# A change to a kernel

A Trainium2 kernel in raw Bass. Each change is traced through the code before it is run; then its result is given, and at the end why.

## The inputs

From the reference program:

~~~python
D_MODEL = 1024
BATCH = 1
SEQ = 512
DEPTH = 1
DEC_BATCH = 1
DEC_SEQ = 64
PAST_LEN = 512
CHUNK = 64
N_META = 16
QBLOCK = 128
EPS = 1e-6
D_SSM = 2 * D_MODEL
SSM_HEAD_DIM = 64
SSM_HEADS = D_SSM // SSM_HEAD_DIM
SSM_GROUPS = 8
SSM_HPG = SSM_HEADS // SSM_GROUPS
D_STATE = 128
CONV_W = 4
D_CONV = D_SSM + 2 * SSM_GROUPS * D_STATE
ATTN_HEADS = 16
ATTN_HEAD_DIM = 64
D_ATTN = ATTN_HEADS * ATTN_HEAD_DIM
D_FF = 2816
OFF_XBC = D_SSM
OFF_DT = OFF_XBC + D_CONV
OFF_Q = OFF_DT + SSM_HEADS
OFF_K = OFF_Q + D_ATTN
OFF_V = OFF_K + D_ATTN
OFF_F = OFF_V + D_ATTN
OFF_GS = OFF_F + ATTN_HEADS
OFF_GA = OFF_GS + D_MODEL
D_IN_PROJ = OFF_GA + D_MODEL
kernel_name = 'fox_ssd_gated_hybrid_stream'
~~~

The reference program's inputs, by name, type and shape:

~~~text
x_prompt: float32 [1, 512, 1024]
x_sample: float32 [1, 64, 1024]
cache_k: float32 [1, 1, 512, 16, 64]
cache_v: float32 [1, 1, 512, 16, 64]
cache_logf: float32 [1, 1, 512, 16]
state_ssm: float32 [1, 1, 32, 64, 128]
state_conv: float32 [1, 1, 3, 4096]
meta_tokens: float32 [16, 1024]
norm_ffn1: float32 [1, 1024]
ffn1_w_in: float32 [1, 1024, 5632]
ffn1_w_out: float32 [1, 2816, 1024]
norm_mix: float32 [1, 1024]
w_in: float32 [1, 1024, 11312]
conv_w: float32 [1, 4, 4096]
conv_b: float32 [1, 4096]
dt_bias: float32 [1, 32]
a_log: float32 [1, 32]
d_skip: float32 [1, 32]
f_bias: float32 [1, 16]
ssm_norm: float32 [1, 2048]
w_br_ssm: float32 [1, 2048, 1024]
w_br_attn: float32 [1, 1024, 1024]
w_out: float32 [1, 1024, 1024]
norm_ffn2: float32 [1, 1024]
ffn2_w_in: float32 [1, 1024, 5632]
ffn2_w_out: float32 [1, 2816, 1024]
norm_final: float32 [1024]
~~~

## The kernel

This version passes the check below. Parts that the changes do not touch are left out, as marked.

~~~python
from contextlib import ExitStack, contextmanager
import concourse.bass as bass
from concourse import mybir
F32 = mybir.dt.float32
F32R = mybir.dt.float32r
BF16 = mybir.dt.bfloat16
ALU = mybir.AluOpType
ACT = mybir.ActivationFunctionType
AX = mybir.AxisListType
P = 128
D = 1024
SAMPLE = 64
# ... lines 13 to 15 left out
TOK = SAMPLE + PROMPT
PAST = 512
KT = D // P
# ... lines 19 to 38 left out
TILES = 5
ROWS = [128, 128, 128, 128, TOK - 512]
HALF = TOK // 2
BANK = 512
# ... lines 43 to 55 left out
class Count:
    def __init__(self, start=0):
        self.n, self.i, self.per = start, None, 0
    def __call__(self, more=0):
        v = self.n + more
        return v if self.i is None or self.per == 0 else self.i * self.per + v
# ... lines 62 to 75 left out
class Duo:
    def __init__(self, ffn, q, into, part, n, fast, d, i, c):
        self.ffn, self.q, self.into, self.part, self.n, self.fast = ffn, q, into, part, n, fast
# ... lines 79 to 82 left out
        first = (PLAIN_IN[ffn] - 1 - q) % 2 == 0
        self.at = (2048 if first else 0) if into else (2560 if n % 2 else 0)
def duos_of(ffn):
    d, i, c, out = (FF_TILES - PLAIN_IN[0]) * ffn, FF_TILES * ffn, 0, []
    for part, (_, nt) in enumerate(PARTS):
        for into, count in ((True, nt), (False, 4)):
            for n in range(count):
                fast = into and len(out) >= PLAIN_IN[ffn]
                out.append(Duo(ffn, len(out), into, part, n, fast, d, i, c))
# ... lines 92 to 119 left out
JOBS = 4 * TILES
STAGES = JOBS + 2
def pieces(duos, ahead=0):
    return [("lin", n, t, ahead, ()) for n in duos for t in range(OUTS[MID[n]])]
def flat(steps):
    for step in steps:
        if step[0] == "lin":
            yield from (inner for _, inner in step[4])
        yield step
QUARTERS = {1: [(0, 0), (0, 2), (0, 3), (0, 5)], 2: [(0, 2), (0, 5), (1, 0), (1, 2)], TILES: [(0, 2), (1, 2), (2, 2), (3, 2)]}
def with_splits(steps):
    out = []
    for step in steps:
        if step[0] == "lin":
            n, t = step[1:3]
            quarters = tuple((3 * k + 2, ("split", n, c, t)) for c, (at, k) in enumerate(QUARTERS[OUTS[MID[n]]]) if at == t)
            step = step[:4] + (tuple(sorted(quarters + step[4], key=lambda inner: inner[0])), )
        out.append(step)
    return out
def conv_steps(g, j, ahead, at):
    kinds = [("tap0",), ("tap", 1), ("tap", 2), ("tap", 3), ("tanh",), ("conv",)]
    return tuple((pos, (kind[0], g, j, ahead) + kind[1:]) for pos, kind in zip(at, kinds))
SPREAD = (8, 13, 19, None, None, None)
NEXT = (None, None, None, 1, 3, 7)
def some(steps):
    return tuple(step for step in steps if step[0] is not None)
def first_pieces(ahead, within=lambda n, t: ()):
# ... lines 147 to 150 left out
    for piece in pieces([0, 1, 2], ahead):
        n, t = piece[1:3]
        inner = tuple(sorted(within(n, t) + conv.get((n, t), ()), key=lambda x: x[0]))
        order.append(piece[:4] + (inner,))
    return with_splits(order)
def ssd_window(duos, g):
    before = {6: [("rows", 1, 0)] * (g == 0)}
    within = {
        0: some(conv_steps(g, 2, 0, (None, None, None, 1, 3, 6)) + conv_steps(g, 3, 0, (7, 10, 14, 18, 22, None))) + ((20, ("prep", g)),),
        1: some(conv_steps(g, 3, 0, (None,) * 5 + (6,))) + ((12, ("cst", g)), ),
        2: ((6, ("s1", g, 0)), (16, ("s1b", g, 0))),
        3: ((0, ("s1", g, 1)), (3, ("s2", g, 0)), (16, ("s1b", g, 1))),
        4: ((0, ("s1", g, 2)), (2, ("s2q", g, 0)), (3, ("s2", g, 1)), (16, ("s1b", g, 2)), (23, ("s2q", g, 1))),
        5: ((0, ("s1", g, 3)), (1, ("s2", g, 2)), (7, ("s1b", g, 3)), (9, ("s1", g, 4)), (9, ("s2q", g, 2)), (10, ("s2", g, 3)),
            (16, ("s1b", g, 4)), (19, ("s2q", g, 3)), (20, ("s2", g, 4))),
        6: ((7, ("s2q", g, 4)), (18, ("s3a", g))),
        7: ((2, ("s3b", g)), (15, ("s3", g)), (22, ("s4", g))),
        8: ((14, ("fetch",)),) * (g == 1),
    }
    if g == 0:
        within[6] += conv_steps(1, 0, 0, (9, 11, 13, 16, 18, 20))
        within[7] += conv_steps(1, 1, 0, (6, 10, 12, 14, 16, 20))
        within[8] += some(conv_steps(1, 2, 0, (6, 10, 16, None, None, None)))
    order = []
    for at, piece in enumerate(pieces(duos)):
        inner = tuple(sorted(within.get(at, ()), key=lambda x: x[0]))
        order += before.get(at, []) + [piece[:4] + (inner,)]
    return with_splits(order)
def heads_window():
    half = 0
# ... lines 181 to 187 stand in the diff
    taken[2, 1] += ((20, ("leave",)), )
    order = first_pieces(1, lambda n, t: taken.get((n, t), ()))
    at = [step[1:3] for step in order].index((0, 2))
    return [("rows", 0, 1)] + order[:at] + [("cache",)] + order[at:]
def gates_window():
    order, half = [], 0
    for at, piece in enumerate(pieces(range(DUOS, DUOS + GATE_DUOS))):
        inner = []
# ... lines 196 to 202 stand in the diff
        elif at == 2 * GATE_DUOS - 3:
            inner = [(11, ("stage", 1))]
        elif at == 2 * GATE_DUOS - 1:
            inner = [(5 + 2 * k, ("oa", k)) for k in range(KT)]
        if at == 1:
            order.append(("cache",))
        if at == 6:
            order.append(("stage", 0))
        order.append(piece[:4] + (tuple(inner),))
    assert half == 2 * STAGES
    return with_splits(order)
OPENING = {(0, 0): ((14, ("rsrow",)),),
           (0, 1): ((0, ("norm", 0)), (12, ("norm", 1))),
           (0, 2): ((0, ("norm", 2)),),
           (0, 3): ((0, ("norm", 3)), (12, ("norm", 4))),
           (0, 4): ((0, ("norm", 5)), (12, ("norm", 6))),
           (1, 0): ((0, ("norm", 7)), (2, ("norm", 8)), (4, ("t1",)), (8, ("t1a",)), (10, ("t2",)), (12, ("t2b",)), (18, ("t2a",)),
                    (20, ("clf",))),
           (1, 1): ((2, ("t3",)), (16, ("t4",)), (22, ("t_out",)), (23, ("rows", 0, 0)))}
FIRST_STEPS = first_pieces(0, lambda n, t: OPENING.get((n, t), ()))
SSD_STEPS = ssd_window([3, 4, 5], 0) + ssd_window([6, 7, 8, 9], 1)
LOOP_STEPS = SSD_STEPS + heads_window()
LAST_STEPS = SSD_STEPS + gates_window()
BY_DVE, BY_ACT = (0, 1, 2, 4, 6), (3, 5, 7)
def shared(n, c):
    return MID[n] == "q1" and c % 2 == 0
def split_cols(n):
    return P if n + 1 < DUOS and MID[n + 1] in ("q0", "q1") else 256
def lin_bank(n, t, first=False):
    if first and n == 0:
        return (3, 2, 0, 1, 0)[t]
    return 3 if n == t == 0 else 2 * ((OUT_AT[n] + t) % 2)
def freed(i, n, t):
    return i * MID_OUTS + (KT + 1 + OUT_AT[n] + t + 1)
def conv_in(i, g, j):
    return freed(i, 3 * g + 1 + j // 2, j % 2)
def conv_tile(i, g, j):
    return i * 4 + (2 * g + j) if j < 2 else i * 2 + (2 * KT + (j - 2) * GROUPS + g)
def job(n):
    return n // 5, (0, 4, 3, 2, 1)[n % 5]
def score_span(t):
    before = PAST if t == 0 else t * P - SAMPLE
    return before, before + ROWS[t]
def key_blocks(t):
    return TILES if t == 0 else t + 1
def fox_ssd_hybrid_kernel(nc, x_prompt, x_sample, cache_k, cache_v, cache_logf, state_ssm, state_conv,
# ... lines 249 to 254 left out
    with ctx:
        def sb(name, shape, dt=F32, scope=ctx):
            return scope.enter_context(nc.sbuf_tensor(name, shape, dt))
        def sem(name):
            return ctx.enter_context(nc.semaphore(name))
        def both(name, shape, scope=ctx):
            with ExitStack() as brief:
                plain = sb(name + "_plain", shape, F32, brief)
            return sb(name, shape, F32R, scope), plain
# ... lines 264 to 274 left out
        ident = sb("ident", [P, P])
        ones = sb("ones", [P, P])
# ... lines 277 to 286 left out
        ps = ctx.enter_context(nc.psum_tensor("ps", [P, 8 * BANK], F32))
        passed, met = sem("passed"), sem("met")
        def bank(b, n, rows=P, at=0):
            return ps[0:rows, b * BANK + at:b * BANK + at + n]
        def halves(b, rows=P, half=HALF):
            return ps[0:rows, b * BANK:(b + 2) * BANK].rearrange("p (a n) -> p a n", a=2)[:, :, 0:half]
        def spare(b, half):
            return ps[:, b * BANK:(b + 4) * BANK].rearrange("p (a n) -> p a n", a=4)[:, :, half:half + half // 2]
# ... lines 295 to 300 left out
        with ExitStack() as s:
            half = HALF
            F1 = {"half": HALF, "tok": TOK}
            F1["h"] = sb("h1", [P, KT, TOK], F32, s)
            F1["hh"], F1["hhf"] = both("hh1", [P, 6, TOK], s)
            F1["hl"] = sb("hl1", [P, 6, TOK], F32R, s)
            F1["sums"] = sb("sums1", [P, 3, 512], F32, s)
            sb("act_behind_z", [P, 1384], F32, s)
            F1["act"] = sb("act1", [P, 2, TOK], F32, s)
            F1["full"] = sb("full1", [P, 2, TOK], F32, s)
            F1["rs"] = sb("rs1", [P, TOK], F32, s)
            F1["ss"] = sb("ss1", [P, TOK], F32, s)
            sb("xt_behind_cv", [P, 1208], F32, s)
            F1["xth"] = sb("xth1", [P, 4, 4, HALF], F32R, s)
            F1["xtl"], F1["xtlf"] = both("xtl1", [P, 4, 4, HALF], s)
            sq_junk = F1["hhf"][:, :, :].rearrange("p a n -> p (a n)")[:, 0:3 * D].rearrange("p (b n) -> p b n", b=3)
            F1["xh"], F1["xl"] = xah, xal
# ... lines 318 to 321 left out
        with ExitStack() as s:
# ... lines 323 to 334 left out
            clf = sb("clf", [P, 4, 16], F32, s)
# ... lines 336 to 430 left out
        gated, full_ready, xhi_ready, x_ready = sem("gated"), sem("full_ready"), sem("xhi_ready"), sem("x_ready")
# ... lines 432 to 434 left out
        rsb_T = sem("rsb_T")
        h_out, h_back = sem("h_out"), [sem("h_back%d" % n) for n in range(KT // 2)]
        dch, ach, gch = sem("dch"), sem("ach"), sem("gch")
# ... lines 438 to 454 left out
        qk_ready, s_free, p_ready, p_T = (sem(n) for n in ("qk_ready", "s_free", "p_ready", "p_T"))
        pt_ready, pv_ready, o_ready, pz_ready = sem("pt_ready"), sem("pv_ready"), sem("o_ready"), sem("pz_ready")
# ... lines 457 to 481 left out
        def normed(g):
            return F1["full"][:, 1, :] if g % 2 else bank(6, TOK)
        X_MIX = 3 * KT
        base_added = (0, ADDED + 4 * KT)
        before_ffn = (KT, KT + UNITS[0] + 1 + 4 * MID_OUTS + GATE_OUTS + 4 * KT)
        def raw_loads(duo, slots):
            slot = slots[duo.s]
            return 32 * (USES[duo.ffn][slot] + duo.q // 2 + 1)
        def unit_out(duo, u):
            return before_ffn[duo.ffn] + 2 * duo.c + u + 1
        def added_by(duo, u):
            return PRIMED + base_added[duo.ffn] + KT * duo.part + 2 * duo.n + u + 1
        def place_free(duo, duos, p):
# ... lines 495 to 497 left out
            if prev.into and p == 4:
                return space_part, duo.ffn + 1
# ... lines 500 to 503 left out
            return lin_out, before_ffn[duo.ffn]
        def space_free(duo, duos):
            if duo.q < 2:
                return lin_out, before_ffn[duo.ffn]
# ... lines 508 to 512 left out
        root_rows = ps[:, 0:4 * BANK].rearrange("p (a n) -> p a n", a=4)[:, :, HALF:BANK]
# ... lines 514 to 528 left out
        def _(sp):
# ... lines 530 to 544 left out
            def ffn(e, win, wout, slots):
                for duo in FFN_DUOS[e]:
                    t0, nt = PARTS[duo.part]
                    s = slots[duo.q % 2]
                    if duo.into:
                        c = (t0 + duo.n) * P
                        if e == 0 and duo.q == 0:
                            sp.dma_start(r(s, 0, KT, 0, P), win[:, :, c:c + P]).then_inc(first_in, 16)
                            for dst, part in input_half(1):
                                sp.dma_start(dst, part).then_inc(x_in[1], 16)
                            load(s, [(r(s, 0, 4, P, 256), win[:, 0:4, c + FF:c + FF + P]), (r(s, 4, KT, P, 256), win[:, 4:KT, c + FF:c + FF + P])])
                            sp.dma_start(prow[:, 0, :], conv_w[0].rearrange("j (t c) -> (j t) c", c=P)).then_inc(conv_in_rows, 16)
                            sp.dma_start(prow[0:96, 2, :], state_conv[0, 0].rearrange("r (t c) -> (r t) c", c=P)).then_inc(conv_in_rows, 16)
                            continue
                        if e == 0 and duo.q == 1:
                            sp.dma_start(dsk[:, :], d_skip[0:1, :].to_broadcast([P, SSM_HEADS])).then_inc(dsk_in, 16)
                            sp.wait_ge(x_in[1], 16 * 5)
                        pair(s, win, c, FF)
                    else:
                        c, m = duo.n * 256, nt // 2
                        load(s, [(r(s, 0, m, 0, 256), wout[:, t0:t0 + m, bass.ds(c, 256)]),
                                 (r(s, m, nt, 0, 256), wout[:, t0 + m:t0 + nt, bass.ds(c, 256)])])
# ... lines 567 to 574 left out
            ffn(0, win1, wout1, (0, 1))
# ... lines 576 to 613 left out
            def mid(now, steps):
                for step in flat(steps):
                    i, kind, g = now, step[0], step[1] if len(step) > 1 else 0
                    if kind == "split" and step[2] == 3:
# ... lines 618 to 620 left out
                        if steps is LAST_STEPS and g + 3 >= DUOS:
                            load_late(g + 3 - DUOS)
                        else:
                            load_mid(now + (steps is LOOP_STEPS and g < 3), g + 3)
# ... lines 625 to 671 left out
                    elif kind == "half" and g in (10, 20):
                        hh = g // 10 + 1
                        sp.wait_ge(s_free, i * JOBS + (PRIMED + 5 * (hh - 1)))
# ... lines 675 to 684 left out
            mid(0, FIRST_STEPS)
# ... lines 686 to 693 left out
            ffn(1, win2, wout2, (1, 0))
# ... lines 695 to 706 left out
        def _(pool):
# ... lines 708 to 723 left out
            def ffn(e, G, slots):
                duos = FFN_DUOS[e]
                pool.wait_ge(*((ss_ready, 2) if e else (xt_made, 4)))
                if e == 0:
                    pool.wait_ge(sq_in, TILES)
                for duo in duos:
                    if not duo.fast:
                        continue
                    slot = slots[duo.s]
                    before = duos[duo.q - 2] if duo.q > 1 else None
                    pool.wait_ge(raw_ready[slot], raw_loads(duo, slots))
                    pool.wait_ge(wl_part, 2 * duo.d)
                    pool.tensor_tensor(G["sums"][:, 0, :].rearrange("p (k c) -> p k c", k=4), chunk(slot, 2, 1), chunk(slot, 2, 2), ALU.add)\
                        .then_inc(s1_made, 1)
                    pool.wait_ge(s2_made, duo.d + 1)
                    pool.tensor_tensor(chunk(slot, 2, 1), chunk(slot, 1, 1), chunk(slot, 2, 1), ALU.subtract).then_inc(s3_made, 1)
            link(pool.memset(ident[:, :], 0.0))
            link(pool.affine_select(out=ident[:, :], in_=ident[:, :], compare_op=ALU.not_equal, fill=1.0,
                                    base=0, pattern=[[-1, P]], channel_multiplier=1))
            pool.memset(epsb[:, :], EPS)
            pool.memset(ones[:, :], 1.0).then_inc(consts, 1)
            pool.tensor_copy(identb[:, :], ident[:, :])
# ... lines 746 to 754 left out
            for c0, _ in CHUNKS:
# ... lines 756 to 758 left out
            for k in range(4):
                input_first(0, F1, k)
            ffn(0, F1, (0, 1))
            pool.wait_ge(dve_free, PRIMED + ADDED)
            pool.dma_start(h_spill, F1["h"][:, :, :].rearrange("p k t -> p (k t)")).then_inc(h_out, 16)
            for dst, src in ((clf[:, :, :], cache_logf[0, 0].rearrange("(a p) h -> p a h", p=P)),
# ... lines 765 to 780 left out
                    return
                if c < 3:
                    pool.wait_ge(hi_part, hparts())
                else:
                    pool.wait_ge(hi_ready, nsplit())
                k = slice(2 * c, 2 * c + 2)
                ins = pool.tensor_tensor(wl[:, slot, k, 0:cols], raw[:, slot, k, 0:cols], wh[:, slot, k, 0:cols].bitcast(F32),
                                         ALU.subtract)
                if c == 3:
                    ins.then_inc(split_done, 1)
            def mid(now, steps):
                for step in flat(steps):
                    i, kind, g = now, step[0], step[1] if len(step) > 1 else 0
                    if kind == "split":
                        split_quarter(1 - MID_SLOT[g], step[2], split_cols(g), shared(g, step[2]))
                    if kind == "lin" and MID[g] == "z":
                        i, t, g = now + step[3], step[2], g // 3
                        if t == 0 and step[3]:
                            pool.wait_ge(yg_ready, now * 10 + (PRIMED + 5))
                        m, b = ROWS[t], (g + t) % 2
                        pool.wait_ge(act_free, freed(i, step[1], t))
                        settle()
                        link(pool.tensor_scalar(zt[0:m, b, :], zt[0:m, b, :], 1.0, None, ALU.add))
                        pool.tensor_tensor(zs[0:m, g, t, :], zt[0:m, b, :], zr[0:m, b, :], ALU.mult).then_inc(z_used, 1)
                    elif kind == "lin" and MID[g] == "x" and step[2] == 0:
                        i, g = now + step[3], g // 3
                        pool.wait_ge(taps_done, i * 8 + (PRIMED + 4 * g))
                        pool.wait_ge(cst_T, i * 2 + (PRIMED + g))
                        settle()
                        hist = par[:, PC_STATE:PC_STATE + 96].rearrange("p (r t) -> p t r", r=3)
                        pool.memset(xp[:, :, CS_ + SAMPLE:CP_], 0.0)
                        pool.tensor_copy(xp[:, 0:2, 0:3], hist[:, bass.ds(i * 4 + 2 * g, 2), :])
                        pool.tensor_copy(xp[:, 2:3, 0:3], hist[:, bass.ds(i * 2 + (16 + g), 1), :])
                        pool.tensor_copy(xp[:, 3:4, 0:3], hist[:, bass.ds(i * 2 + (24 + g), 1), :]).then_inc(hist_ready, 1)
                    elif kind == "s1":
                        t = step[2]
                        m, b, hs, tau = ROWS[t], (t + g) % 2, i * 8 + 4 * g, PRIMED + 5 * g + t
                        xv = xbt[0:m, b, 0:256].rearrange("p (h c) -> p h c", h=4)
                        pool.wait_ge(xb_ready, i * 10 + (tau + 1))
                        pool.wait_ge(yd_ready, i * 10 + (tau - 1))
                        pool.wait_ge(y_used, i * 10 + (tau - 1))
                        def by_column(dst, src):
                            return pool.tensor_tensor(dst[0:m, b, :].rearrange("p (h c) -> p h c", h=4), xv,
                                                      src.unsqueeze(2).to_broadcast([m, 4, HD]), ALU.mult)
                        by_column(xdd, tokt[0:m, t, bass.ds(hs + 64, 4)]).then_inc(xdd_ready, 1)
                        by_column(xsk, dsk[0:m, bass.ds(hs, 4)])
                        by_column(xd, tokt[0:m, t, bass.ds(hs + 32, 4)]).then_inc(xd_ready, 1)
                    elif kind == "fetch":
                        pool.wait_ge(ssd_left, i + 1)
                        settle()
                        pool.memset(pp[:, :, 0:SAMPLE], 0.0).then_inc(pz_ready, 1)
                    elif kind == "stage":
# ... lines 833 to 841 left out
            mid(0, FIRST_STEPS)
            pool.wait_ge(h_out, 16)
            pool.wait_ge(x_ready, X_MIX)
# ... lines 845 to 848 left out
            n = X_MIX + KT
            for src, t0 in ((os_spill, 0), (os_spill, KT)):
                with looped(pool, 4, [], []) as i:
                    for b in range(2):
                        pool.wait_ge(x_ready, i * 2 + (n + b - 1))
# ... lines 854 to 861 left out
            for k in range(KT):
                pool.wait_ge(x_ready, n + k + 1)
# ... lines 864 to 869 left out
            ffn(1, G2, (1, 0))
        @block.scalar
        def _(act):
# ... lines 873 to 880 left out
            def split(slot, free_at, cols=256, nk=KT, to=None):
                act.wait_ge(raw_ready[slot], split_uses(slot))
                act.wait_ge(*free_at) if isinstance(free_at, tuple) else act.wait_ge(lin_out, free_at)
                to = slot if to is None else to
# ... lines 885 to 891 left out
            def split_uses(slot):
                st.uses[slot].up()
                u = st.uses[slot]
                return u.n * 32 if u.i is None or u.per == 0 else u.i * (32 * u.per) + u.n * 32
            def square(m, to=None):
                if m >= 3:
                    act.wait_ge(sq_used, SQUARES[roots.n] + m - 2)
                to = G["sq"] if to is None else to
# ... lines 900 to 921 left out
            def ffn(e, slots, b):
# ... lines 923 to 941 left out
                def snap(duo, which):
                    n, before = duo.s, duos[duo.q - 2] if duo.q > 1 else None
                    act.wait_ge(prod_done, 7 * duo.d + (1, 3, 4, 6)[which])
                    if which == 0:
                        if not duos[duo.q - 1].into:
                            act.wait_ge(dve_free, added_by(duos[duo.q - 1], 1))
                        elif before is None:
# ... lines 949 to 951 left out
                    elif which == 1 and before is not None and before.into:
# ... lines 953 to 986 left out
                for duo in duos:
# ... lines 988 to 1017 left out
                    else:
                        if duo.n == 0:
                            hidden_upper(prev)
                        if after is None:
# ... lines 1022 to 1043 left out
            G = F1
# ... lines 1045 to 1065 left out
            ffn(0, (0, 1), 0)
# ... lines 1067 to 1075 left out
            def stage(i, n):
                k = n - 1
                if 0 <= k < JOBS:
                    t = job(k)[1]
                    m, nb = ROWS[t], key_blocks(t)
                    act.wait_ge(p_T, i * JOBS + (k + 1))
                    if k >= 2:
                        act.wait_ge(pv_ready, i * JOBS + (k - 1))
# ... lines 1084 to 1086 left out
                if n < JOBS:
                    t = job(n)[1]
                    m = ROWS[t]
                    act.wait_ge(s_free, i * JOBS + (PRIMED + n + 1))
                    if n >= 4:
                        act.wait_ge(o_ready, i * JOBS + (n - 3))
                    act.activation(scores(t), scores(t), ACT.Exp, scale=-1.0, bias=mx[0:m, n % 4:n % 4 + 1],
                                   accum_out=rsum[0:m, n % 4:n % 4 + 1]).then_inc(p_ready, 1)
            def mid(now, steps):
                for step in flat(steps):
# ... lines 1097 to 1101 left out
                    elif kind == "lin":
                        i = now + step[3]
                        k, t, n, g = MID[g], step[2], g, g // 3
                        b, m = lin_bank(n, t, steps is FIRST_STEPS), ROWS[t]
                        act.wait_ge(lin_out, st.out.up())
                        if k == "z":
                            zb = (g + t) % 2
                            act.wait_ge(z_used, i * 10 + (PRIMED + 5 * g + t - 1))
                            if steps is FIRST_STEPS:
# ... lines 1111 to 1140 left out
                    elif kind == "norm" and g < KT:
                        act.wait_ge(sc_ready, g + 1)
                        upper_g(xah, g, NORM_MIX, normed(g))
                    elif kind == "t1a":
# ... lines 1145 to 1147 left out
                        act.activation(tb[:, :], tb[:, :], ACT.Ln, bias=ones[0:48, 0:1]).then_inc(t_act, 1)
                    elif kind == "t2a":
# ... lines 1150 to 1228 left out
                    elif kind == "enter":
                        act.wait_ge(ssd_left, i + 1)
                        for n in range(3):
                            act.wait_ge(ktok_T, i * 3 + (n + 1))
                            m, t1 = ROWS[2 * n], min(2 * n + 2, TILES)
                            act.activation(ktok[0:m, 2 * n:t1, :].rearrange("p t c -> p (t c)"), bank(4 + n, 256 * (t1 - 2 * n), m),
# ... lines 1235 to 1248 left out
            mid(0, FIRST_STEPS)
# ... lines 1250 to 1254 left out
            def x_upper(dst, k, b):
                u = stage[b]
                u.up()
                act.wait_ge(stage_in[b], u.n * 32 if u.i is None else u.i * (32 * u.per) + u.n * 32)
# ... lines 1259 to 1287 left out
            ffn(1, (1, 0), 4)
# ... lines 1289 to 1304 left out
        def _(dve):
# ... lines 1306 to 1313 left out
            def split(slot, cols=256, nk=KT, to=None):
                to = slot if to is None else to
# ... lines 1316 to 1318 left out
            def x_lower(dst, k, src, hi):
                dve.wait_ge(xhi_ready, xhi.up())
                dve.tensor_tensor(dst[:, bass.ds(k, 1), 0:2 * half], src, hi[:, bass.ds(k, 1), 0:2 * half].bitcast(F32), ALU.subtract)\
                    .then_inc(x_ready, 1)
            def lower_g(dst, hi, m, which):
                dve.wait_ge(xhi_ready, xhi.up())
                dve.scalar_tensor_tensor(out=dst[:, m, 0:2 * half], in0=G["h"][:, m, :],
                                         scalar=par[:, PC_NORM + KT * which + m:PC_NORM + KT * which + m + 1],
                                         in1=hi[:, m, 0:2 * half].bitcast(F32), op0=ALU.mult, op1=ALU.subtract).then_inc(x_ready, 1)
            def gather(m, of=None):
                last = KT - 2 if of is not None else KT - 1
# ... lines 1330 to 1337 left out
                ins = dve.tensor_tensor(G["ss"][:, :], G["ss"][:, :], (G["sq"] if of is None else of)[:, m % 2, :], ALU.add)
# ... lines 1339 to 1367 left out
            def ffn(e, slots):
# ... lines 1369 to 1438 left out
                for duo in duos:
# ... lines 1440 to 1477 left out
                    else:
# ... lines 1479 to 1481 left out
                        if after is None:
# ... lines 1483 to 1505 left out
            G = F1
# ... lines 1507 to 1516 left out
            ffn(0, (0, 1))
# ... lines 1518 to 1528 left out
            def stage(i, n):
                k = n - 2
                if k >= 0:
                    hh, t = job(k)
                    m = ROWS[t]
                    dve.wait_ge(pv_ready, i * JOBS + (k + 1))
                    link(dve.reciprocal(rinv[0:m, k % 4:k % 4 + 1], rsum[0:m, k % 4:k % 4 + 1]))
                    dve.tensor_scalar(otok[0:m, t, HD * hh:HD * hh + HD], bank(7, HD, m, at=256),
                                      rinv[0:m, k % 4:k % 4 + 1], None, ALU.mult).then_inc(o_ready, 1)
                if n < JOBS:
# ... lines 1539 to 1541 left out
                    diagonal = bias[0:m, hh % 2, PAST:PAST + m] if t == 0 else bias[0:m, hh % 2, PAST + P + before:PAST + P + w]
                    link(dve.tensor_tensor(diagonal, diagonal, negmask[0:m, min(t, 1), 0:m], ALU.add))
                    dve.wait_ge(qk_ready, i * JOBS + (n + 1))
                    if n >= 2:
                        dve.wait_ge(p_T, i * JOBS + (n - 1))
                    bs = bias[0:m, hh % 2, 0:PAST + P] if t == 0 else bias[0:m, hh % 2, PAST + P:PAST + P + w]
                    dve.sem_inc(met, 1)
                    dve.tensor_tensor_reduce(out=scores(t), in0=bank(4, w, m, at=BANK - before), in1=bs, scale=1.0, scalar=LEAST,
                                             op0=ALU.add, op1=ALU.min, accum_out=mx[0:m, n % 4:n % 4 + 1]).then_inc(s_free, 1)
            def mid(now, steps):
                for step in flat(steps):
                    i, kind, g = now, step[0], step[1] if len(step) > 1 else 0
                    if kind == "half" and g % 2 == 0:
                        stage(i, g // 2)
                    elif kind == "norm":
                        if g < KT:
                            dve.wait_ge(rsb_T, 1)
                            if g >= 2:
                                dve.wait_ge(x_ready, X_MIX - KT + g - 1)
                            dve.tensor_tensor(normed(g), F1["h"][:, g, :], bank(4, TOK), ALU.mult).then_inc(sc_ready, 1)
                        if g:
                            k = g - 1
                            dve.wait_ge(xhi_ready, xhi.up())
                            dve.scalar_tensor_tensor(out=xal[:, k, :], in0=normed(k),
                                                     scalar=par[:, PC_NORM + KT * NORM_MIX + k:PC_NORM + KT * NORM_MIX + k + 1],
                                                     in1=xah[:, k, :].bitcast(F32), op0=ALU.mult, op1=ALU.subtract).then_inc(x_ready, 1)
                    elif kind == "t1":
                        dve.wait_ge(act_free, KT + 1)
                        link(dve.tensor_tensor(tx[:, :], tx[:, :], bank(4, TOK, 48), ALU.mult))
                        link(dve.tensor_scalar(tx[:, :], tx[:, :], tcol[:, 0:1], tcol[:, 2:3], ALU.add, ALU.mult))
                        dve.scalar_tensor_tensor(out=tb[:, :], in0=tx[:, :], scalar=-1.0, in1=tx[:, :], op0=ALU.mult, op1=ALU.min)\
                            .then_inc(t_dve, 1)
                    elif kind == "t2":
                        dve.wait_ge(t_act, 2)
                        dve.tensor_scalar(tcol[0:32, 3:4], tcol[0:32, 4:5], -1.0, None, ALU.mult)
                        link(dve.scalar_tensor_tensor(out=tx[:, :], in0=tx[:, :], scalar=0.0, in1=tb[:, :], op0=ALU.max, op1=ALU.add))
                        link(dve.tensor_scalar(tsteps[:, :], tx[:, :], tcol[:, 3:4], None, ALU.mult))
                        link(dve.tensor_tensor_scan(tsum[:, :], scanm[:, :], tsteps[:, :], 0.0, ALU.mult, ALU.add))
                    elif kind == "t2b":
                        for n, (c0, c1) in enumerate(CHUNKS):
                            ins = dve.tensor_scalar(tdec[:, c0:c1], tsum[0:32, c0:c1], -1.0, tsum[0:32, c1 - 1:c1], ALU.mult, ALU.add)
                        ins.then_inc(t_dve, 1)
                    elif kind == "t3":
                        dve.tensor_copy(tstack[0:32, :], tsum[0:32, :])
                        dve.tensor_copy(tstack[32:64, :], tx[0:32, :])
                        dve.wait_ge(t_act, 3)
                        dve.memset(tstack[96:128, SAMPLE:P], 0.0)
                        dve.tensor_tensor(tstack[64:96, :], tdec[:, :], tx[0:32, :], ALU.mult).then_inc(t_dve, 1)
                        link(dve.tensor_copy(tcm[:, :], tsum[32:48, 0:SAMPLE + META]))
                        dve.wait_ge(t_pe, 1)
                        link(dve.tensor_tensor_scan(tcs[:, 0:PAST], ones[0:16, 0:1].to_broadcast([16, PAST]), bank(5, PAST, 16), tcm[:, SAMPLE + META - 1:SAMPLE + META],
                                                    ALU.mult, ALU.add))
                        dve.tensor_scalar(tcs[:, PAST:PAST + SAMPLE], tcm[:, 0:SAMPLE], tcs[:, PAST - 1:PAST], None, ALU.add)
# ... lines 1595 to 1697 left out
            mid(0, FIRST_STEPS)
# ... lines 1699 to 1703 left out
            G = G2
# ... lines 1705 to 1747 left out
            ffn(1, (1, 0))
# ... lines 1749 to 1759 left out
        def _(pe):
# ... lines 1761 to 1768 left out
            def unit(slot, j, xh, xl, nk, b, before_last=None, between=lambda at: None, tiles_after=None, at=None, part_done=False):
                at = 2048 * slot if at is None else at
                for k in range(nk):
                    if tiles_after is not None:
                        pe.wait_ge(x_ready, tiles_after + k + 1)
                    if before_last is not None and k == nk - 1:
                        before_last()
                    for w, x in ((wh, xh), (wh, xl), (wl, xh)):
                        for a in range(2):
                            ins = pe.matmul(bank(b + a, half), as_row(w)[:, at + 256 * k + j * P:at + 256 * k + (j + 1) * P], x[:, k, a * half:(a + 1) * half],
                                            start=(k == 0 and w is wh and x is xh), stop=(k == nk - 1 and w is wl))
                        if k == 1 and w is wl and part_done:
                            ins.then_inc(space_part, 1)
                        if k == nk - 1 and w is wl:
                            ins.then_inc(lin_out, 1)
                        between(3 * k + (w is wl) + (x is xl or w is wl))
                st.out.up()
            def token_tile(slot, t, b, between, xh, xl):
                m = ROWS[t]
                for k in range(KT):
                    for w, x in ((wh, xh), (wh, xl), (wl, xh)):
                        ins = pe.matmul(bank(b, 256, m), x[:, k, t * P:t * P + m], w[:, slot, k, :],
                                        start=(k == 0 and w is wh and x is xh), stop=(k == KT - 1 and w is wl))
                        if k == KT - 1 and w is wl:
                            ins.then_inc(lin_out, 1)
                        between(3 * k + (w is wl) + (x is xl or w is wl))
                st.out.up()
            def sum_squares(b):
                pe.wait_ge(ss_ready, roots.up())
                for a in range(4):
                    ins = pe.matmul(bank(b + a, half // 2, at=half), ones[:, :], G["ss"][:, a * half // 2:(a + 1) * half // 2],
                                    start=True, stop=True)
                ins.then_inc(ss_summed, 1)
            def ffn(e, G, sums, opening=lambda at: None, closing=None):
# ... lines 1803 to 1809 left out
                def banks_free(duo):
# ... lines 1811 to 1813 left out
                    if before is None:
# ... lines 1815 to 1823 left out
                def fast(duo):
                    banks_free(duo)
                    for p, name, b, start in PRODUCTS:
# ... lines 1827 to 1834 left out
                        for k in range(4):
                            for w, low in ((wh, 0), (wh, 1), (wl, 0)):
                                ins = pe.matmul(bank(duo.b + b, half), as_row(w)[:, 512 * p + P * k:512 * p + P * (k + 1)], operand(name, k, low),
                                                start=(start and k == 0 and w is wh and low == 0), stop=(k == 3 and w is wl),
                                                skip_group_check=not start)
                        ins.then_inc(prod_done, 1)
                def root_out():
                    pe.wait_ge(col_ready, 1)
                    for t in range(TILES):
                        m, to = ROWS[t], (t, half) if t < 4 else (0, half + P)
                        ins = pe.matmul(bank(to[0], m, at=to[1]), rcol[0:m, t:t + 1].to_broadcast([m, P]), ident[0:m, 0:m], start=True, stop=True)
                    ins.then_inc(row_T, 1)
                for duo in duos:
                    if duo.fast:
                        fast(duo)
                        continue
                    if e or duo.q:
                        duo_split()
                    else:
                        pe.wait_ge(first_split, 1)
                    banks_free(duo)
                    for u in range(2):
                        if u and not e and duo.q == 0:
                            duo_split()
                        m = 2 * duo.n + u
                        if duo.into:
                            sum_at = n_at if duo.q == q_at and u == u_at else None
                            unit(0, u, xh, xl, KT, duo.b + 2 * u, tiles_after=xr() - KT if duo.q == u == 0 else None, at=duo.at,
                                 part_done=u == 1 and duos[duo.q + 1].fast, between=opening if duo.q == u == 0 else lambda now: (sum_squares(b) if e else root_out()) if now == sum_at else None)
                            continue
                        if m == KT - 1 and duo.part == len(PARTS) - 1 and closing is not None:
                            closing()
                        end = duos[duo.q - 1 - duo.n]
                        if m == 0:
                            pe.wait_ge(hid_ready, end.i)
                        unit(0, u, hh, hl, duo.nt, duo.b + 2 * u, at=duo.at,
                             before_last=(lambda: pe.wait_ge(hid_ready, end.i + 1)) if m == 0 else None)
                st.dve.up(ADDED)
# ... lines 1873 to 1884 stand in the diff
                if f % 4 == 0:
                    pe.wait_ge(x_in[f // 4], 16 * 5)
                if f >= 3:
                    pe.wait_ge(act_free, f - 2)
                for t in range(TILES):
                    ins = turn(bank(turned(f), ROWS[t], at=t * P), xin[0:ROWS[t], t, f * P:(f + 1) * P])
                ins.then_inc(lin_out, 1)
            def opening(at):
                if at % 3 == 2 and at // 3 + 3 < KT:
                    feature_tile(at // 3 + 3)
                if at == 3 * KT - 1:
                    pe.wait_ge(act_free, KT)
                    pe.wait_ge(conv_in_rows, 32)
                    turn(bank(5, P, at=HALF), prow[:, 0, :])
                    turn(bank(4, 96, at=HALF), prow[0:96, 2, :]).then_inc(conv_T, 1)
            feature_tile(0)
            feature_tile(1)
# ... lines 1902 to 1908 stand in the diff
            def by_token(b, squares, rows, first):
                for t in range(TILES):
                    m = rows[t]
                    ins = pe.matmul(bank(b, 1, m, at=504 + t), squares[:, t * P:t * P + m], ones[:, 0:1], start=first and t == 0,
# ... lines 1913 to 1922 stand in the diff
            st.act.up()
            xr.up(KT)
            def give(i, k):
                hh, t = job(k)
                m, nb = ROWS[t], key_blocks(t)
# ... lines 1928 to 1933 stand in the diff
                        kw, v = P, vc[:, b, c] if b < 4 else vt[:, 0, c]
                    else:
                        kw = P if b < 4 else ROWS[4]
                        v = vt[0:kw, b, c]
                    ins = pe.matmul(bank(7, HD, m, at=256), pt[0:kw, k % 2, b * P:b * P + m], v, start=(b == 0), stop=(b == nb - 1))
                ins.then_inc(pv_ready, 1)
            def score(i, n):
                hh, t = job(n)
                p = hh // 2
                m, (before, w) = ROWS[t], score_span(t)
                if n == 0:
                    pe.wait_ge(ktok_ready, i * 3 + 3)
                    pe.wait_ge(kc_ready, i * 2 + 2)
                else:
                    pe.wait_ge(s_free, i * JOBS + (PRIMED + n))
                q = qz[:, hh, t * P:t * P + m]
                pe.matmul(bank(4, before, m, at=BANK - before), q, kcT[:, p, :] if t == 0 else kT[:, p, SAMPLE:t * P],
                          start=True, stop=True)
                pe.matmul(bank(5, m, m), q, kT[:, p, t * P:t * P + m], start=True, stop=True).then_inc(qk_ready, 1)
            def turn_probs(i, k):
                t = job(k)[1]
                m = ROWS[t]
                pe.wait_ge(p_ready, i * JOBS + (k + 1))
                if k == 1:
# ... lines 1958 to 1964 stand in the diff
                    ins = turn(bank(6, m, kw, at=b * P), src)
                ins.then_inc(p_T, 1)
            def half_stage(i, h):
                n = h // 2
                if h % 2:
                    if 0 <= n - 1 < JOBS:
                        turn_probs(i, n - 1)
                    return
                if n >= 2:
                    give(i, n - 2)
                if n < JOBS:
                    score(i, n)
            def mid(i, steps):
                for step in steps:
                    kind, g = step[0], step[1] if len(step) > 1 else 0
                    if kind == "half":
                        half_stage(i, g)
                    elif kind == "lin":
                        n, t = step[1], step[2]
                        def between(now, within=step[4]):
                            mid(i, [inner for at, inner in within if at == now])
                        k, b = MID[n], lin_bank(n, t, steps is FIRST_STEPS)
                        if t == 0:
# ... lines 1988 to 1992 left out
                        elif steps is FIRST_STEPS and (n, t) in ((0, 3), (1, 0)):
# ... lines 1994 to 1997 left out
                        if k in ("z", "v"):
                            now_x = (xuh, xul) if steps is FIRST_STEPS else (xah, xal)
                            token_tile(MID_SLOT[n], t, b, between, *now_x)
                        else:
                            fresh = xr() - KT if steps is FIRST_STEPS and n == 1 and t == 0 else None
                            unit(MID_SLOT[n], t, xah, xal, KT, b, between=between, tiles_after=fresh)
                    elif kind == "rsrow":
                        pe.wait_ge(rs_ready, roots())
                        for t in range(TILES):
                            m = ROWS[t]
                            ins = pe.matmul(bank(4, m, at=t * P), rcol[0:m, t:t + 1].to_broadcast([m, P]), ident[0:m, 0:m],
                                            start=True, stop=True)
                        ins.then_inc(rsb_T, 1)
                    elif kind == "clf":
# ... lines 2012 to 2014 left out
                        for a in range(4):
                            ins = turn(bank(5, P, 16, at=a * P), clf[:, a, :])
# ... lines 2017 to 2108 left out
                    elif kind == "leave":
                        pe.wait_ge(o_ready, i * JOBS + JOBS)
# ... lines 2111 to 2114 left out
            mid(0, FIRST_STEPS)
# ... lines 2116 to 2120 left out
            pe.wait_ge(s_free, PRIMED + 4 * JOBS)
            pe.wait_ge(act_free, st.act())
            for xh, xl in ((G["xbh"], G["xbl"]), (xah, xal), (G["xbh"], G["xbl"]), (xah, xal)):
                xr.up(KT)
                for n, s in enumerate((1, 0, 1, 0)):
                    duo_split()
                    for u in range(2):
                        pe.wait_ge(dve_free, st.dve(PRIMED - 1))
                        unit(s, u, xh, xl, KT, 2 * (2 * (n % 2) + u), tiles_after=xr() - KT if n == u == 0 else None)
                        st.dve.up()
            xr.up(KT)
            def last_turn(f):
                pe.wait_ge(sc_ready, KT + f + 1)
                if f < 4:
                    pe.wait_ge(dve_free, PRIMED + base_added[1] + ADDED - KT + 4 + f + 1)
                elif f - 4 in BY_ACT:
                    pe.wait_ge(finb_ready, BY_ACT.index(f - 4) + 1)
                else:
                    pe.wait_ge(fin_ready, BY_DVE.index(f - 4) + 1)
                for t in range(TILES):
                    m = DENSE_ROWS[t]
                    ins = turn(bank(2 * (f % 4), P, m, at=t * P), weighted(f)[:, t * P:t * P + m])
                ins.then_inc(fin_T, 1)
            def first_turns():
                last_turn(0)
# ... lines 2146 to 2157 stand in the diff
        "norm_ffn1", "ffn1_w_in", "ffn1_w_out", "norm_mix", "w_in", "conv_w", "conv_b", "dt_bias", "a_log", "d_skip",
        "f_bias", "ssm_norm", "w_br_ssm", "w_br_attn", "w_out", "norm_ffn2", "ffn2_w_in", "ffn2_w_out", "norm_final"]
_OUTS = [(1, SEQ, D), (1, SAMPLE, D), (1, 1, PROMPT, HEADS, HD), (1, 1, PROMPT, HEADS, HD), (1, 1, PROMPT, HEADS),
         (1, 1, SSM_HEADS, HD, NSTATE), (1, 1, 3, D_CONV), (1, 1, SAMPLE, HEADS, HD), (1, 1, SAMPLE, HEADS, HD),
         (1, 1, SAMPLE, HEADS), (1, 1, SSM_HEADS, HD, NSTATE), (1, 1, 3, D_CONV)]
def kernel(**inputs):
    import numpy as _np
    import concourse.bacc as _bacc
    from concourse import mybir as _mybir
    from concourse.bass_utils import run_bass_kernel_spmd as _run
    nc = _bacc.Bacc("TRN2", target_bir_lowering=False, num_devices=1)
    arrays, args = {}, []
    for name in _INS:
        a = _np.ascontiguousarray(inputs[name])
        arrays[f"in_{name}_dram"] = a
        args.append(nc.dram_tensor(f"in_{name}_dram", a.shape, _mybir.dt.from_np(a.dtype), kind="ExternalInput").ap())
    for i, shape in enumerate(_OUTS):
        args.append(nc.dram_tensor(f"out_{i}_dram", shape, _mybir.dt.float32, kind="ExternalOutput").ap())
    fox_ssd_hybrid_kernel(nc, *args)
    r = _run(nc, [arrays], core_ids=[0])
    return tuple(r.results[0][f"out_{i}_dram"] for i in range(len(_OUTS)))
~~~

## The check

Each version is built for the chip and then run in the instruction-level simulator with its race detector on. The run must end, and the outputs must be finite and agree with the reference within bounds. A version can fail by a data race, a semaphore race, a deadlock, NaN or inf, wrong values, a read of memory that it has not written, or a refusal by the build. The simulator fills memory that was never written with NaN and refuses most reads of bytes that still belong to an earlier tile.

## Change 1, to the kernel above

~~~diff
--- before.py
+++ after.py
@@ -181,7 +181,7 @@
     taken = {}
     for (n, t), more in zip([(0, 2), (0, 3), (0, 4), (1, 0), (1, 1), (2, 0), (2, 1)], (4, 6, 6, 8, 8, 8, 4)):
         room = 3 * KT // (1 if (n, t) != (2, 1) else 2)
-        taken[n, t] = tuple(((m // 2 * 2 + 2) * room // more - (1 if m % 2 else 2), ("half", half + m)) for m in range(more))
+        taken[n, t] = tuple(((m // 2 * 2 + 2) * room // more - 2, ("half", half + m)) for m in range(more))
         half += more
     assert half == 2 * STAGES
     taken[0, 0] = ((11, ("enter",)), )
@@ -196,7 +196,7 @@
         if at == 0:
             inner = [(11, ("enter",))]
         elif half < 2 * STAGES:
-            inner = [((m // 2 + 1) * 3 * KT // 2 - (1 if m % 2 else 2), ("half", half + m)) for m in range(4)]
+            inner = [((m // 2 + 1) * 3 * KT // 2 - 2, ("half", half + m)) for m in range(4)]
             half += 4
         elif at == 2 * GATE_DUOS - 4:
             inner = [(6, ("leave",))]
@@ -1873,12 +1873,8 @@
             def turn(out, in_):
                 k = in_.shape[0]
                 return pe.transpose(out, in_, ident[0:k, 0:k])
-            def idle_products(out, n):
-                for _ in range(n):
-                    pe.matmul(out, ident[:, :], ones[:, 0:out.shape[-1]], start=True, stop=True)
             G = F1
             pe.wait_ge(consts, 1)
-            idle_products(bank(7, P), 22)
             pe.wait_ge(par_in, 16 * 6)
             turn(bank(3, 80), prow[0:80, 1, :]).then_inc(par_T, 1)
             def feature_tile(f):
@@ -1902,7 +1898,7 @@
             pe.wait_ge(par_ready, 1)
             feature_tile(2)
             xr.up(KT)
-            ffn(0, F1, (1, 1, 2, 0), opening)
+            ffn(0, F1, (1, 0, 18, 0), opening)
             xr.up(KT)
             duo_split()
             pe.wait_ge(dve_free, st.dve(PRIMED - 3))
@@ -1913,10 +1909,9 @@
                                     stop=not first, skip_group_check=True)
                 return ins
             def token_sums(at):
-                if at == 13:
+                if at == 17:
                     pe.wait_ge(ss_ready, roots.up())
                     by_token(7, F1["ss"], ROWS, True)
-                if at == 17:
                     pe.wait_ge(sq_ready, KT)
                     by_token(7, F1["full"][:, 1, :], ROWS, False).then_inc(ss_summed, 1)
             unit(0, 0, xuh, xul, KT, 0, tiles_after=xr() - KT, between=token_sums)
@@ -1928,6 +1923,8 @@
                 pe.wait_ge(pt_ready, i * JOBS + (k + 1))
                 if k == 0:
                     pe.wait_ge(vc_in, i * 16 + 16)
+                else:
+                    pe.wait_ge(o_ready, i * JOBS + k)
                 for b in range(nb):
                     c = slice(HD * hh, HD * hh + HD)
                     if t == 0:
@@ -1958,7 +1955,6 @@
                     pe.wait_ge(pz_ready, i + 1)
                 if k >= 1:
                     pe.wait_ge(pt_ready, i * JOBS + k)
-                    pe.wait_ge(o_ready, i * JOBS + k)
                 for b in range(key_blocks(t)):
                     kw = P if b < 4 or t == 0 else ROWS[4]
                     src = p0[:, b * P:b * P + P] if t == 0 else pp[0:m, t % 2, b * P:b * P + kw]
@@ -2146,12 +2142,11 @@
                 last_turn(1)
             ffn(1, G2, (0, 1, 2, 4), closing=first_turns)
             last_turn(2)
-            idle_products(bank(5, P, at=BANK - P), 8)
             pe.wait_ge(ss_ready, roots.up())
             by_token(1, G["ss"], DENSE_ROWS, True)
+            last_turn(3)
             pe.wait_ge(sq_ready, 3 * KT)
             by_token(1, G["full"][:, 1, :], DENSE_ROWS, False).then_inc(ss_summed, 1)
-            last_turn(3)
             for f in range(4, KT):
                 last_turn(f)
 _INS = ["x_prompt", "x_sample", "cache_k", "cache_v", "cache_logf", "state_ssm", "state_conv", "meta_tokens",
~~~

### Trace

1. The hunks, in order.
 - `heads_window` and `gates_window`: odd halves move from offset `-1` to `-2`, onto the product position of their even half.
 - `idle_products` goes, with its 22 matmuls into bank 7 columns 0..127 and its 8 into bank 5.
 - `ffn(0, F1, (1, 1, 2, 0), opening)` becomes `(1, 0, 18, 0)`. This shifts `root_out` (banks 0..3, `col_ready`, `row_T`).
 - `token_sums`: the `at == 13` work moves to 17 (bank 7, columns 504 up, `ss_ready`).
 - `give` gains `wait_ge(o_ready, i * JOBS + k)` for k >= 1, and `turn_probs` loses the same wait.
 - Tail: `last_turn(3)` moves between the two `by_token(1, ...)` calls.

2. Half positions. In the heads window, piece (0, 2) has more = 4 and room = 24. Old positions for m = 0..3 were 10, 11, 22, 23; new ones are 10, 10, 22, 22. Piece (2, 1) has more = 4 and room = 12, giving 4, 4, 10, 10. Does the sort swap a pair? It keys on `x[0]` alone and is stable, and the tuple is built in m order, so half 2n still precedes half 2n+1. In the gates window the four become 10, 10, 22, 22. The PE order stays give(n-2), score(n), turn_probs(n-1), and the counts still meet `assert half == 2 * STAGES`.

3. Idle products. Does a later matmul need bits or data from them? `by_token(7, ..., True)` starts with `start=first and t == 0` on 128 rows. By the Trainium skill's page on PSUM, that clears the written bits over the whole bank and every quadrant written. Later columns 505..508 then find clear bits and overwrite. The printed removed helper contains no wait or increment, so no semaphore count shifts. Nothing printed reads its output.

4. `root_out`. With TOK = 592 and half = 296, it writes columns 296..423 of banks 0..3 and columns 424..503 of bank 0. The `between` value 18 occurs once, at k = 6 with wh and xh, so it is issued once. Could its `start=True` break an open group? Only if duo 1 unit 0 accumulates in banks 0..3. The line setting `duo.b` is left out, as are the producer of `col_ready` and the unpacking of `sums`. The matmuls go to fixed banks in both versions, and only their position inside duo 1 moves. No failure follows from the printed lines.

5. `token_sums`. Value 17 is k = 5 with wl and xh. Both sums now run there in the same order: the first has `start` at t = 0, the second has none and accumulates. `unit(0, 0, ..., 0, ...)` works in banks 0 and 1, clear of bank 7. The first sum waits longer but still precedes the sole `ss_summed` increment.

6. Tail. `last_turn(3)` writes from bank `2 * (3 % 4)` = 6, with t = 4 at 512 spilling into bank 7. The open sums are in bank 1, columns 504..508, so its starts clear no bits there. It waits `sc_ready` and `dve_free`, both already waited on before the edit. The `fin_T` order remains 2, 3, 4.

7. The moved wait, first as a guard for `give`. `give(i, k)` writes `bank(7, HD, m, at=256)`, columns 256..319. DVE reads job k-1 from those columns and then increments `o_ready`. Waiting for k before writing job k closes that reuse. At k = 1 the wait is for 1; at k = 10, for 10; at k = 19, for 19. Could it deadlock? The k-th `o_ready` comes early in DVE `stage(k+1)`, which needs `pv_ready` k from give(k-1). Its preceding stage needs qk of job k and the transposes of job k-2. On PE, all of these precede give(k). No cycle.

8. Next, what else did the wait guard in `turn_probs`? The line is `ins = turn(bank(6, m, kw, at=b * P), src)`, with `for b in range(key_blocks(t))`. For t = 0 and t = 4, `key_blocks` is 5, so b = 4 has at = 512. Since `bank(b, n, rows, at)` starts at `b * BANK + at` = 3072 + 512 = 3584, which is 7 * 512, the fifth block lies in bank 7. Its columns are 0..127, on partitions 0..127 for t = 0 and on 0..79 for t = 4.

9. So `turn_probs` writes bank 7 while DVE may still read job k-1's output there. Run k = 1: `job(1)` gives t = 4, hence five blocks. At half 4, PE issues give(0), which writes bank 7 columns 256..319 and increments `pv_ready` to 1, then score(2). Half 5 now follows at once with turn_probs(1). DVE `stage(2)` waits `pv_ready` 1, does the reciprocal, then reads `bank(7, HD, m, at=256)`.

10. Does a remaining wait order that read before the fifth transpose? `p_ready` 2 means exp of job 1 is done; exp needs `s_free` from DVE `stage(1)`, which precedes the read in `stage(2)`. `pz_ready` concerns the zeroed part of `pp`. `pt_ready` 1 is ACT's copy of job 0, which give(0) itself had to wait for. score(2) waits `s_free` PRIMED + 2, again from `stage(1)` or earlier. None implies that the `stage(2)` read has ended. Only the removed `o_ready` 1 did.

11. The same holds at k = 5 (t = 0), with five blocks against the output of job 4, and at k = 6 (t = 4) against job 5. At k = 2 (t = 3), only four blocks fill bank 6, so there is no clash. At k = 15 (t = 0) and k = 16 (t = 4) it recurs. The byte ranges differ, 0..127 against 256..319, but the bank and quadrants are the same. The Trainium skill's page on PSUM states that a TensorE write and a VectorE read in one bank and quadrant collide even at disjoint columns. It also says to guard by bank and quadrant, not by address.

12. Can timing hide it? Both accesses become ready when give(0) ends: DVE does a reciprocal first, while PE does two score matmuls and four transposes before the fifth. They are close in time and unordered. Values would be unharmed if each access ran alone, so a detector keyed on bytes alone would miss this pair.

13. Weighing. Steps 2 to 7 show no deadlock or wrong count in the printed lines. The fault met first is the unordered bank 7 pair of PE transpose and DVE read, at job 1 of the attention stage, repeated for every t = 0 and t = 4 job after the first. The forecast is a PSUM bank conflict reported as a data race; the remaining doubt is whether disjoint columns of one bank are flagged.

Verdict before the run: it fails with a data race (chance of passing: 27 in 100).

### Result

The version failed with a data race.

~~~text
PsumBankConflict: PSUM bank conflict (core 0): DVE READ(ps) and the earlier PE WRITE(ps) both use PSUM bank 7, partitions 0-31, and nothing orders them: the earlier instruction is PE instruction #4269 and engine DVE is only synchronized with PE instructions through #4262.
Prior Instruction I-14772 :  PE Matmult out=[dt.float32@ps_set+3584:[[4096, 80], [1, 80]]] in=[dt.float32@ident_set:[[128, 80], [1, 80]], dt.float32@pp_set+512:[[1184, 80], [1, 80]]] start_tensor_calc=True stop_tensor_calc=True is_transpose=True tile_size=(128, 128) tile_position=(0, 0)  update:S[p_T]++1
Current Instruction I-7015 : DVE TensorScalarPtr wait:S[dch]>=96 out=[dt.float32@otok_set:[[1280, 128], [1, 64]]] in=[dt.float32@ps_set+3840:[[4096, 128], [1, 64]], dt.float32@rinv_set:[[4, 128], [1, 1]]] op0=AluOpType.mult reverse0=False op1=AluOpType.bypass reverse1=False apply_transpose=False is_tensor_scalar_addr=False is_scalar_tensor_tensor=False is_tensor_tensor_scan=False negate_second_output=False  update:S[o_ready]++1
  F
~~~

## Trying a fix

Steps 8 to 10 found it: PE #4269 is job 1's fifth transpose (`ps_set+3584`, `p_T`), and the DVE read at `ps_set+3840` increments `o_ready`. `turn_probs` needs its `o_ready` wait back; the one in `give` comes too late.

~~~diff
--- before.py
+++ after.py
@@ -1956,4 +1956,5 @@
                 if k >= 1:
                     pe.wait_ge(pt_ready, i * JOBS + k)
+                    pe.wait_ge(o_ready, i * JOBS + k)
                 for b in range(key_blocks(t)):
                     kw = P if b < 4 or t == 0 else ROWS[4]
~~~

The read of job k-1 now ends before any transpose of job k reaches bank 7, as in the passing kernel; the wait in `give` becomes redundant and adds no cycle. No count or space changes. The remaining risk is a fault further on: the moved halves change their order against splits at positions 11, 17 and 23, and `last_turn(3)` moves in the tail. Printed waits cover bank reuse there, so passing is likely. Chance of passing: 82 in 100.

The patched version passed the check.

The run confirms that the restored wait cures the fault; the patched version was not run on a chip. It gives up the overlap of job k's transposes with DVE's read of job k-1, even for jobs with four blocks or fewer; `give` keeps a redundant wait. The forecast's "splits at positions 11, 17 and 23" is false: `k` in `QUARTERS` is at most 5, so no split lies past 17. A split at 11 needs `k` = 3, which `QUARTERS` gives only for one output, and no piece that holds halves in the heads window belongs to such a duo. The other hunks were not tested alone.

## Why change 1 failed

The rule is by bank and quadrant, not by address, as the Trainium skill's PSUM page states and the check applies. Before the change, the `o_ready` wait in `turn_probs` protected both helpers: PE issues turn_probs(k) before give(k).

A chip would be harmed when the two accesses overlap: that page measured a TensorE write against a VectorE read at disjoint columns raising `PSUM_COLLISION` and spoiling the read.

The trace in hindsight. Steps 8 to 10 decided it.

Step 8 is false on "Its columns are 0..127, on partitions 0..127 for t = 0 and on 0..79 for t = 4": for t = 4, m is 80, so the columns are 0..79. Step 11 repeats it in "0..127 against 256..319" where t = 4. The bank and the conclusion do not change.

Step 12 is false on "Both accesses become ready when give(0) ends": the transposes of job 1 also wait for `p_ready` 2, which the end of give(0) does not imply. The two accesses are still unordered.

The result settles the doubt in step 13: disjoint columns of one bank are flagged. Step 4 rested on left-out lines (`duo.b`, the unpacking of `sums`), as did step 10 on what ACT does before `pt_ready`. The patched version passed with the other hunks in place, so none of them made the check fail.

To carry over. When a wait is moved between two PE helpers, list every PSUM bank each helper writes, including a loop whose last block runs past its named bank, and check that each write is still ordered against every other engine's reads and writes of that bank and quadrant, even at other columns.
